# A change to a kernel

A Trainium2 kernel in raw Bass. Each change is traced through the code before it is run; then its result is given, and at the end why.

## The inputs

From the reference program:

~~~python
D_MODEL = 1024
BATCH = 1
SEQ = 512
DEPTH = 2
CTX_LEN = 256
GRID_W = 64
BLOCK = 128
WINDOW = 128
ROPE_BASE = 10000.0
EPS = 1e-6
NEG_INF = -1e30
H_A = 8
HKV_A = 2
G_A = H_A // HKV_A
HD_A = 64
SCALE_A = HD_A ** -0.5
H_B = 8
Q_LORA = 384
KV_LORA = 256
NOPE_B = 64
ROPE_B = 32
V_B = 64
SCALE_B = (NOPE_B + ROPE_B) ** -0.5
W_C = 512
CONV_K = 3
W_BRANCH = 512
IN_SIZES = (H_A * HD_A, HKV_A * HD_A, HKV_A * HD_A, W_BRANCH,
            Q_LORA, KV_LORA, ROPE_B, W_BRANCH,
            W_C, W_C, W_C, W_BRANCH,
            D_MODEL, D_MODEL, D_MODEL)
D_IN = sum(IN_SIZES)
HEAD_DIM = 64
Q_BLOCK = 128
NEG_BIG = -1e30
F_MIN = 1e-6
A_HEADS = 6
A_KV_HEADS = 2
ROPE_THETA = 10000.0
B_HEADS = 4
B_KEY_DIM = 64
B_CHUNK = 64
C_HEADS = 6
C_KV_HEADS = 2
C_BRANCHES = ((128, 1), (512, 4), (2048, 16))
D_FF = 2816
CONV_W = 3
A_W = A_HEADS * HEAD_DIM
B_W = B_HEADS * HEAD_DIM
B_K = B_HEADS * B_KEY_DIM
C_W = C_HEADS * HEAD_DIM
MIX_W = A_W + B_W + C_W
IN_W = sum(SPLITS)
def setup_inputs(seed=0):
    out = dict(first_inputs(seed))
    for name, value in second_inputs(seed + 1).items():
        if name != "x":
            out[name + "_2"] = value
    return out
def setup_inputs(seed=0):
    import zlib
    import numpy as np
    out = dict(_drawn_inputs(seed))
    spreads = {}
    factors = {'sink': 8.0,
     'g_qa': 8.0,
     'g_kva': 8.0,
     'b_ada_2': 2.681,
     'norm_g_2': 4.975,
     'a_q_norm_2': 8.0,
     'a_k_norm_2': 8.0,
     'b_out_norm_2': 8.0,
     'c_q_norm_2': 8.0,
     'c_k_norm_2': 8.0,
     'conv_b_2': 7.842}
    for name, (base, spread) in spreads.items():
        noise = np.random.default_rng([zlib.crc32(name.encode()), seed]).standard_normal(out[name].shape)
        drawn = base * np.exp(spread * noise) if base else spread * noise
        out[name] = jnp.asarray(drawn.astype(out[name].dtype))
    for name, factor in factors.items():
        out[name] = (out[name] * factor).astype(out[name].dtype)
    return out
~~~

## The kernel

This version passes the check below. Parts that the changes do not touch are left out, as marked.

~~~python
import numpy as np
import concourse.bass as bass
from concourse import mybir
from contextlib import ExitStack
F32 = mybir.dt.float32
F32R = mybir.dt.float32r
I32 = mybir.dt.int32
ALU = mybir.AluOpType
ACT = mybir.ActivationFunctionType
AX = mybir.AxisListType
P = 128
DM = 1024
KD = DM // P
SEQ = 512
CTX = 256
NT = SEQ + CTX
NXB = SEQ // P
NTB = NT // P
DEPTH = 2
EPS = 1e-6
ARENA_KB = 207
NEG = -1e30
# ... lines 23 to 27 left out
IN2 = dict(aq=0, ak=384, av=512, bq=640, bff=896, bfb=1152, bi=1408, bg=1664,
           cq=1920, ck=2304, cv=2432)
DFF = 2816
# ... lines 31 to 60 left out
    for name, key, source, start, n in rows:
# ... lines 62 to 68 left out
VECTOR_BATCHES, COLUMN = vector_rows()
VCOLS = P * len(VECTOR_BATCHES)
def rope_tables(half, theta_dim, rows):
    pos_row = np.repeat(np.arange(rows, dtype=np.float32), 64)
    pos_col = np.tile(np.arange(64, dtype=np.float32), rows)
    inv = (np.float32(10000.0) ** (-np.arange(0, theta_dim, 2, dtype=np.float32) / np.float32(theta_dim))).astype(np.float32)
    return pos_row, pos_col, inv
def constants():
    ident = np.eye(P, dtype=np.float32)
# ... lines 78 to 88 left out
    def joint(rot_dim):
        row, col, inv = rope_tables(None, rot_dim // 2, rows)
# ... lines 91 to 101 left out
    after = np.where(k <= q, 0.0, NEG).astype(np.float32)
    one = np.concatenate([ident, ones, blocks, rotation(P, 64), rot_b, prev, after,
                          np.cos(ang_a), np.sin(ang_a), np.cos(ang_b), np.sin(ang_b)], 1)
    row, col, inv = rope_tables(None, 32, rows)
# ... lines 106 to 109 left out
    count = np.zeros(d.shape, np.float64)
# ... lines 111 to 113 left out
    bias = [np.where(count > 0, -float(s) * np.abs(d) + np.log(np.maximum(count, 1)), NEG) for s in slopes]
    bias = np.concatenate(bias, 1)
# ... lines 116 to 128 left out
class Ledger:
    def __init__(self, known):
        self.known, self.events, self.count = known, {}, {}
    def up(self, sem, key=None):
        n = self.count[sem.name] = self.count.get(sem.name, 0) + 1
        if key is not None:
            assert (sem.name, key) not in self.events, (sem.name, key)
            self.events[sem.name, key] = n
        return sem, 1
    def at(self, sem, key):
        if sem.name.startswith("evacuated"):
            return self.events["use", key]
        return self.known[sem.name, key] if self.known else 1
    def slot(self, key):
        return self.events["slot", key]
def program(nc, D, out, known, stop=None):
    led = Ledger(known)
    up, at = led.up, led.at
    ctx = ExitStack()
    with ctx:
        BASE = 16544
        ctx.enter_context(nc.sbuf_tensor("arena", [P, ARENA_KB * 256], F32))
        def place(name, shape, kb, dt=F32):
            return nc.alloc_sbuf_tensor_at(name, shape, dt, offset=BASE + int(kb * 1024))
# ... lines 153 to 163 left out
        RAWK = WK + 60
        NRAW, NWS = 3, 2
        RAW = [place(f"RAW{i}", [P, 1024], RAWK + 4 * i) for i in range(NRAW)]
# ... lines 167 to 169 left out
        CK = RAWK + 34
        VEC = place("VEC", [P, VCOLS], CK)
        CK += VCOLS * 4 / 1024
        CONST = place("CONST", [P, 4 * P + 32 + 2 * P], CK)
        CK += (6 * P + 32) * 4 / 1024
        ROPE = place("ROPE", [P, 4 * SEQ], CK)
        CK += 8
        ident, ones, blockones, rot_a = (CONST[:, i * P:(i + 1) * P] for i in range(4))
        rot_b = CONST[64:96, 512:544]
        mask_prev, mask_next = CONST[:, 544:672], CONST[:, 672:800]
        cos_a, sin_a, cos_b, sin_b = (ROPE[:, i * SEQ:(i + 1) * SEQ] for i in range(4))
        ROT2 = place("ROT2", [P, P], CK); CK += .5
        SINK = place("SINK", [P, DEPTH * HEADS_A], CK); CK += .0625
        MOD1 = place("MOD1", [P, 24, 2], CK); CK += .1875
        MOD1b = place("MOD1b", [P, 24, 2], CK); CK += .1875
        MOD2 = [place(f"MOD2{i}", [P, 48], CK + .1875 * i) for i in range(2)]; CK += .375
        MOD1 = [MOD1, MOD1b]
        SCG = place("SCG", [P, KD, 2], CK); CK += .0625
        SC = place("SC", [P, 24], CK); CK += .125
        CS = place("CS", [P, 24], CK); CK += .125
        GG = place("GG", [P, KD, 2], CK); CK += .0625
# ... lines 191 to 196 stand in the diff
        rowinv = [SMALL[:, 4 + i:5 + i] for i in range(3)]
        smalls = SMALL[:, 8:64]
        YH = place("YH", [P, 4, NT], WK, F32R)
        YL = place("YL", [P, 4, NT], WK + 12, F32R)
        YTOK = place("YTOK", [P, NTB, 512], WK + 24)
        SZ = [place(f"SZ{i}", [P, NT], WK + 36 + 3 * i) for i in range(2)]
# ... lines 203 to 220 left out
        QA = place("QA", [P, 4, NT], WK)
        KA = place("KA", [P, NT], WK + 12)
# ... lines 223 to 231 left out
        VROWS = place("VROWS", [P, len(VECTOR_BATCHES) * P], WK)
        HH2 = place("HH2", [P, KD, SEQ], R0, F32R)
        HL2 = place("HL2", [P, KD, SEQ], R0 + 16, F32R)
        XH2 = place("MIXH", [P, KD, SEQ], R0 + 32, F32R)
        XL2 = place("MIXL", [P, KD, SEQ], R0 + 48, F32R)
        B0 = R0 + 64
# ... lines 238 to 242 left out
        ACC2 = place("ACC2", [P, SEQ], R0 + 128)
        RSTD2 = place("RSTD2", [P, SEQ], R0 + 130)
        Q2 = place("Q2", [P, 3, SEQ], B0)
        K2 = place("K2", [P, SEQ], B0 + 6)
        V2 = place("V2", [P, NXB, P], B0 + 8)
        Y2 = place("Y2", [P, NXB, 384], B0 + 10)
# ... lines 249 to 257 stand in the diff
        VCH2 = place("VCH2", [P, SEQ], B0 + 16)
        VCHB = [place(f"VCHB{i}", [P, SEQ], B0 + 32 + 2 * i) for i in range(2)]
        QH = place("QH", [P, 2, SEQ], B0)
        FS = place("FS", [P, 4, SEQ], B0 + 4)
        LF = place("LF", [P, 4, SEQ], B0 + 12)
        KK = place("KK", [P, 4, SEQ], B0 + 20)
        VH = place("VH", [P, NXB, 256], B0 + 28)
        QP = [place(f"QP{i}", [P, SEQ], B0 + 32 + 2 * i) for i in range(2)]
        KP = [place(f"KP{i}", [P, SEQ], B0 + 36 + 2 * i) for i in range(2)]
        DD = [place(f"DD{i}", [P, SEQ], B0 + 40 + 2 * i) for i in range(2)]
        EE = [place(f"EE{i}", [P, SEQ], B0 + 44 + 2 * i) for i in range(2)]
        DIAG = [place(f"DIAG{i}", [P, 2, SEQ], B0 + 48 + 4 * i) for i in range(2)]
# ... lines 270 to 282 left out
        product_ready = sem("product_ready")
        evacuated = [sem(f"evacuated{g}") for g in range(4)]
# ... lines 285 to 302 left out
        to_pe = sem("to_pe")
        to_pool = sem("to_pool")
        act_out = sem("act_out")
# ... lines 306 to 316 left out
        def exponentials(eng, kind, l, n):
            if kind == "c":
                eng.wait_ge(probs_ready, at(probs_ready, (kind, l, n)))
            else:
                key = (kind, l, n, "s")
                eng.wait_ge(evacuated[led.slot(key)], at(evacuated[led.slot(key)], key))
        def vec(name, key, i=0):
# ... lines 324 to 329 left out
        def attention_units(kind, l):
            got = []
# ... lines 332 to 367 left out
        def _(pe):
# ... lines 369 to 371 left out
            def open_group(key, g=None):
                if g is None:
                    g = group[0] % 4
                    group[0] += 1
                led.events["slot", key] = g
                if uses[g]:
                    pe.wait_ge(evacuated[g], uses[g])
                uses[g] += 1
                led.events["use", key] = uses[g]
                return psum[g]
            def take(key, loads):
                n = len(units)
                s = sum(1 for u in units if u[2])
                units.append((key, loads, True))
                led.events["unit", key] = n
                pe.wait_ge(w_low, s + 1)
# ... lines 388 to 396 stand in the diff
                    for i, (a, b) in enumerate(((w[0], H), (w[0], L), (w[1], H))):
                        for t0, tn in segs(T):
                            ins = nc.tensor.matmul(ps[0:width, t0:t0 + tn], a, b[:, k0 + k, t0:t0 + tn],
                                                   start=first and k == 0 and i == 0,
                                                   stop=last and k == kt - 1 and i == 2)
                return ins
            def token_major(ps, unit, kt, width, H, L, tb, off=0, stride=P):
                wh, wl = unit
                for k in range(kt):
                    w = [x[:, k * stride:k * stride + width] for x in (wh, wl)]
                    for i, (a, b) in enumerate(((H, w[0]), (H, w[1]), (L, w[0]))):
                        ins = nc.tensor.matmul(ps[:, off:off + width], a[:, k, tb * P:(tb + 1) * P], b,
# ... lines 409 to 412 left out
            def gemm1(l, name, j, col, T, width=P, new=None):
                unit = w_in1((l, name, j), l, col)
                ps = open_group((l, name, j))
                channels(ps, unit, KD, 0, width, HH, HL, T, new=new).then_inc(*up(product_ready, (l, name, j)))
# ... lines 417 to 433 left out
            def norm_sum(key, acc, T, mat=ones):
                pe.wait_ge(to_pe, at(to_pe, key))
# ... lines 436 to 439 left out
            def attention(kind, l, us, q_of, k_of, v_of, ready, piece=None):
                def scores(n):
                    h, qb, k0, nloc, nctx = us[n]
                    ready(n, "scores")
                    ps = open_group((kind, l, n, "s"), n % 2)
                    q, pieces, at_col = q_of(n), [], 0
# ... lines 446 to 453 left out
                def transposes(n):
                    h, qb, k0, nloc, nctx = us[n]
                    kb = (nloc + nctx) // P
# ... lines 457 to 462 left out
                def values(n):
                    h, qb, k0, nloc, nctx = us[n]
                    kb = (nloc + nctx) // P
# ... lines 466 to 485 left out
            def got(key):
                g = led.slot(key)
                pe.wait_ge(evacuated[g], at(evacuated[g], key))
# ... lines 489 to 507 left out
            def merge(l, b, T):
                for j in range(4):
                    gemm1(l, Z1[b], j, IN1[Z1[b]] + j * P, T)
                    if b < 2:
                        if j == 0:
                            last = len(attention_units("AB"[b], l)) - 1
# ... lines 514 to 520 left out
            def branch(l, b, T):
                for m0 in range(0, KD, 2):
                    chunk = chunk_beside(l, b, m0)
                    unit = take((l, "wb", b, m0), [("w_branch", (l * 3 + b) * 512, 4, m0 * P, 2 * P, 2 * P)])
                    for m in (m0, m0 + 1):
                        ps = open_group((l, "br", b, m))
                        channels(ps, unit, 4, (m % 2) * P, P, YH, YL, T, stride=2 * P,
                                 new=None if m else lambda k: (l, "y", b, k)).then_inc(
# ... lines 529 to 537 left out
            def first_layer(l):
# ... lines 539 to 551 left out
                unit = take((l, "wv"), [("w_kvb_v", l * 256, 2, 0, 512, 512)])
# ... lines 553 to 587 left out
                def ready(n, what):
                    h = n // per_head
                    if what == "scores" and n % per_head == 0:
                        got((l, "k", h))
                        pe.wait_ge(to_pe, at(to_pe, (l, "qb", h)))
                        if h == 0:
                            pe.wait_ge(to_pe, at(to_pe, (l, "kr")))
                    if what == "values" and n == 0:
                        for tb in range(NTB):
                            got((l, "vb", tb))
# ... lines 598 to 604 left out
                for j in range(5):
                    T_j = T if j < 4 else NT
                    if j < 4:
                        col = [IN1["qa"] + j * 64, IN1["qa"] + (j + 4) * 64]
                        unit = take((l, "qa", j), [("w_in", l * DM, KD, col[0], 64, P),
                                                   ("w_in", l * DM, KD, col[1], 64, P, 64)])
                    else:
                        unit = w_in1((l, "qa", j), l, IN1["ka"])
                    ps = open_group((l, "qa", j))
                    channels(ps, unit, KD, 0, P, HH, HL, T_j).then_inc(*up(product_ready, (l, "qa", j)))
# ... lines 615 to 625 left out
                def ready_a(n, what):
                    if n == 0 and what == "scores":
                        pe.wait_ge(to_pe, at(to_pe, (l, "qa", 4)))
# ... lines 629 to 641 left out
                for m in range(KD):
                    unit = take((l, "wo", m), [("w_o", l * DM, KD, m * P, P, P)])
                    ps = open_group((l, "o", m))
                    channels(ps, unit, KD, 0, P, MH, ML, T, new=None if m else lambda k: (l, "m", k)).then_inc(*up(product_ready, (l, "o", m)))
                    given_back((l, "wo", m))
                norm_sum((l, "post"), ACC, T)
            def rotate_a(l, j):
                got((l, "qa", j))
                ps = open_group((l, "qa_rot", j))
                nc.tensor.matmul(ps[:, 0:SEQ], rot_a, QRAW[j % 2][:, 0:SEQ], start=True, stop=True).then_inc(
                    *up(product_ready, (l, "qa_rot", j)))
            for l in range(DEPTH):
# ... lines 654 to 665 stand in the diff
                ps = open_group(("2", l, name))
                for tb in range(NXB):
# ... lines 668 to 690 stand in the diff
                          lambda n: Q2[hd(us[n][0]), us[n][0] % 3, us[n][1] * P:(us[n][1] + 1) * P],
                          lambda n, s, m: K2[hd(us[n][0]), s:s + m],
                          lambda n, tb: V2[:, tb, hd(us[n][0])], ready)
                got((a, l, len(us) - 1, "o"))
                for j in range(3):
                    ps = open_group(("2", l, a + "yT", j))
# ... lines 697 to 712 stand in the diff
                    for j in range(2):
                        gemm2(l, name, j, IN2[name] + j * P,
                              new=None if j or name != "bff" else lambda k: ("2", l, "h", 0, k))
                for j in range(2):
                    gemm2(l, "bq", j, IN2["bq"] + j * P)
                for j in range(2):
                    gemm2(l, f"bi{j}ch", 0, IN2["bi"] + j * P)
                for j in range(2):
                    gemm2(l, "bg", j, IN2["bg"] + j * P)
                    turn_values2(l, f"bi{j}", VCHB[j])
                for t in range(2):
                    for d in range(2):
                        for i in range(len(LEVELS)):
                            pe.wait_ge(to_pe, at(to_pe, ("2", l, "qp", t, d, i)))
# ... lines 727 to 735 left out
                        pe.wait_ge(to_pe, at(to_pe, ("2", l, "cross", t, d)))
# ... lines 737 to 761 left out
                pe.wait_ge(to_pe, at(to_pe, ("2", l, "otok")))
# ... lines 763 to 769 left out
            def second_layer(l):
# ... lines 771 to 774 left out
                for m in range(KD):
                    unit = take(("2", l, "wout", m), [("w_out_2", l * DM, KD, m * P, P, P)])
                    ps = open_group(("2", l, "out", m))
                    channels(ps, unit, KD, 0, P, XH2, XL2, SEQ, new=None if m else lambda k: mixed_key(l, k)).then_inc(
# ... lines 779 to 781 left out
                for j in range(KF):
                    for s in range(2):
                        unit = take(("2", l, "up", j, s), [("w_up_2", l * DM, KD, s * DFF + j * P, P, P)])
                        ps = open_group(("2", l, "up", j, s))
                        channels(ps, unit, KD, 0, P, HH2, HL2, SEQ,
                                 new=None if j or s else lambda k: ("2", l, "h", 1, k)).then_inc(
                            *up(product_ready, ("2", l, "up", j, s)))
                        given_back(("2", l, "up", j, s))
                for m in range(KD):
                    ps = open_group(("2", l, "down", m))
                    for i, (k0, kt) in enumerate(((0, 8), (8, 8), (16, 6))):
                        unit = take(("2", l, "down", m, i), [("w_down_2", l * DFF + k0 * P, kt, m * P, P, P)])
                        ins = channels(ps, unit, kt, 0, P, FH, FL, SEQ, k0=k0, first=i == 0, last=i == 2,
                                       new=None if m else lambda k: ("2", l, "f", k))
# ... lines 796 to 820 left out
        def _(sp):
# ... lines 822 to 830 left out
            for b, batch in enumerate(VECTOR_BATCHES):
                for used, source, start, n in batch:
                    dst = VROWS[used:used + n, b * P:(b + 1) * P]
# ... lines 834 to 838 left out
            for n, (key, loads, split) in enumerate(units):
# ... lines 840 to 844 left out
                for load in loads:
                    source, row0, kt, col, width, stride = load[:6]
                    off = load[6] if len(load) > 6 else 0
                    dst = RAW[n % NRAW][:, off:off + (kt - 1) * stride + width] if width == stride else \
                        RAW[n % NRAW][:, 0:kt * stride]
                    if width == stride:
                        dst = dst.rearrange("p (k c) -> p k c", k=kt)
                    else:
                        dst = dst.rearrange("p (k c) -> p k c", k=kt)[:, :, off:off + width]
# ... lines 854 to 882 left out
        for n, (key, loads, split) in enumerate(units):
# ... lines 884 to 893 left out
        def _(act):
# ... lines 895 to 904 left out
            def ready(key):
                act.wait_ge(product_ready, at(product_ready, key))
                return psum[led.slot(key)]
            def freed(key):
                return up(evacuated[led.slot(key)], key)
# ... lines 910 to 952 left out
            def attention(kind, l, us, width, dve_turns):
# ... lines 954 to 957 left out
                for n in range(N + 1):
                    if n < N:
                        h, qb, k0, nloc, nctx = us[n]
# ... lines 961 to 972 left out
            def evac_t(kind, l, us, n):
                h, qb, k0, nloc, nctx = us[n]
# ... lines 975 to 1009 left out
            def first_layer(l):
# ... lines 1011 to 1018 left out
                for j in range(6):
# ... lines 1020 to 1026 left out
                    else:
                        A(KR[64:96, :], ps[64:96, 0:NT], ACT.Copy).then_inc(*freed(key))
                ahead((l, "wv"), 0)
                own = lambda key: (lambda i: act.wait_ge(evacuated[led.slot((l, key, i))],
# ... lines 1031 to 1037 left out
                for tb in range(NTB):
# ... lines 1039 to 1042 left out
                    A(VB[:, tb, :], ps[:, 0:512], ACT.Copy).then_inc(*freed(key))
# ... lines 1044 to 1048 left out
                A(VCH[:, :], ps[:, 0:NT], ACT.Copy).then_inc(*freed(key))
                for j in range(5):
# ... lines 1051 to 1054 left out
                    if j >= 2:
                        act.wait_ge(to_pe, at(to_pe, (l, "qa", j - 2)))
                    A(QRAW[j % 2][:, 0:Tj], ps[:, 0:Tj], ACT.Copy, scale=0.125 if j < 4 else 1.0).then_inc(*freed(key))
                    if j == 0:
                        key = (l, "va")
                        ps = ready(key)
                        A(VA[:, :, :].rearrange("p b v -> p (b v)"), ps[:, 0:NT], ACT.Copy).then_inc(*freed(key))
                attention("A", l, attention_units("A", l), 0, (0, 1))
                merge(l, 0, T)
                for j in range(4):
# ... lines 1065 to 1067 left out
                    if j:
                        act.wait_ge(evacuated[led.slot((l, "uc", j - 1))],
                                    at(evacuated[led.slot((l, "uc", j - 1))], (l, "uc", j - 1)))
                    A(CU[:, 0:T], ps[:, 0:T], ACT.Copy).then_inc(*freed(key))
# ... lines 1072 to 1075 left out
                for m in range(KD):
# ... lines 1077 to 1079 left out
                    A(OUT[:, m, 0:T], ps[:, 0:T], ACT.Copy).then_inc(*freed(key))
                norm((l, "post"), [OUT[:, m, 0:T] for m in range(KD)], SQ, T, DM, RSTD,
                     lambda m: act.wait_ge(evacuated[led.slot((l, "o", m))], at(evacuated[led.slot((l, "o", m))], (l, "o", m))))
# ... lines 1083 to 1086 left out
            def norm2(l, i):
# ... lines 1088 to 1093 left out
                for k in range(KD):
                    high(("2", l, "h", i, k), HH2[:, k, :], SEQ)
            def heads2(l, a):
                key = ("2", l, a + "vch", 0)
                ahead(key)
                ps = ready(key)
                A(VCH2[:, :], ps[:, 0:SEQ], ACT.Copy).then_inc(*freed(key))
                for j in range(4):
                    key = ("2", l, a + "q", j)
# ... lines 1103 to 1114 stand in the diff
                        key = ("2", l, a + "v")
                        ps = ready(key)
                        A(V2[:, :, :].rearrange("p b v -> p (b v)"), ps[:, 0:SEQ], ACT.Copy).then_inc(*freed(key))
                root2(l, a, 3)
                attention(a, l, [(h, qb, 0, SEQ, 0) for h in range(HEADS_2) for qb in range(NXB)], 0,
                          (0, 1) if a == "c" else (1, 2))
                for j in range(3):
# ... lines 1122 to 1131 stand in the diff
                    key = ("2", l, name, j)
                    ahead(key)
                    ps = ready(key)
                    A(FS[:, n, :], ps[:, 0:SEQ], ACT.Sigmoid).then_inc(*freed(key))
                for j in range(2):
                    key = ("2", l, "bq", j)
                    ahead(key)
                    ps = ready(key)
                    A(QH[:, j, :], ps[:, 0:SEQ], ACT.Copy).then_inc(*freed(key))
                for j in range(2):
# ... lines 1142 to 1144 left out
                    A(VCHB[j][:, :], ps[:, 0:SEQ], ACT.Copy).then_inc(*freed(key))
                for j in range(2):
# ... lines 1147 to 1152 left out
                    A(VH[:, :, j * P:(j + 1) * P], ps[:, 0:SEQ].rearrange("p (b v) -> p b v", v=P), ACT.Copy).then_inc(
                        *freed(key))
                for n in range(4):
                    act.wait_ge(to_act, at(to_act, ("2", l, "f", n)))
                    A(LF[:, n, :], FS[:, n, :], ACT.Ln).then_inc(*up(act_out, ("2", l, "lf", n)))
                for t in range(2):
                    for d in range(2):
                        n = 2 * d + t
                        for i in range(len(LEVELS)):
                            act.wait_ge(to_act, at(to_act, ("2", l, "dd", t, d, i)))
                            if i == 0:
                                sign = 1.0 if d == 0 else -1.0
                                A(EE[0][:, :], DD[0][:, :], ACT.Exp, scale=sign).then_inc(
                                    *up(act_out, ("2", l, "ee", t, d, "q")))
                                A(EE[1][:, :], DD[0][:, :], ACT.Exp, scale=-sign).then_inc(
                                    *up(act_out, ("2", l, "ee", t, d, 0)))
                            else:
                                e = (i + 1) % 2
                                if i != 2:
                                    act.wait_ge(to_pe, at(to_pe, ("2", l, "qp", t, d, max(i - 2, 0))))
                                if i >= 2:
                                    act.wait_ge(pool_out, at(pool_out, ("2", l, "kp", t, d, i - 2)))
                                A(EE[e][:, :], DD[i % 2][:, :], ACT.Exp, scale=-1.0).then_inc(
                                    *up(act_out, ("2", l, "ee", t, d, i)))
                        act.wait_ge(to_act, at(to_act, ("2", l, "dx", t, d)))
                        A(EE[0][:, :], PREF(n), ACT.Exp).then_inc(*up(act_out, ("2", l, "ex", t, d, 0)))
                        A(EE[1][:, :], DD[1][:, :], ACT.Exp, scale=-1.0).then_inc(*up(act_out, ("2", l, "ex", t, d, 1)))
# ... lines 1180 to 1182 left out
                A(smalls[:, 24:40], smalls[:, 24:40], ACT.Sqrt, bias=epsb[:, 0:1], scale=1.0 / 64).then_inc(
# ... lines 1184 to 1186 left out
            def second_layer(l):
# ... lines 1188 to 1194 left out
                for j in range(KF):
                    for s in range(2):
# ... lines 1197 to 1203 left out
                        A(U[:, :], ps[:, 0:SEQ], ACT.Identity, bias=vec("conv_b", l, c),
                          scale=vec("conv2", (l, 1), c)).then_inc(*up(act_out, ("2", l, "u", j, s)))
# ... lines 1206 to 1222 left out
        def _(pool):
# ... lines 1224 to 1289 left out
            def recurrence(l):
# ... lines 1291 to 1297 left out
                for t in range(2):
                    for d in range(2):
                        n = 2 * d + t
                        for i in range(len(LEVELS)):
                            pool.wait_ge(act_out, at(act_out, ("2", l, "ee", t, d, i)))
# ... lines 1303 to 1338 left out
        def _(dve):
            V = nc.vector
            def ready(key):
                dve.wait_ge(product_ready, at(product_ready, key))
                return psum[led.slot(key)]
            def freed(key):
                return up(evacuated[led.slot(key)], key)
            def own(key):
                dve.wait_ge(evacuated[led.slot(key)], at(evacuated[led.slot(key)], key))
            def step(ins, key=None):
                s, _ = up(dve_step, key)
                ins.then_inc(s, 1)
                dve.wait_ge(s, led.count[s.name])
# ... lines 1352 to 1361 left out
            def norm(key, tiles, sq, acc, rstd, T):
                for i in range(tiles):
                    dve.wait_ge(act_out, at(act_out, (key, "sq", i)))
                    if i == 0:
                        step(V.tensor_copy(acc[:, 0:T], sq[0][:, 0:T]), (key, "add", 0))
                    elif i < tiles - 1:
                        step(V.tensor_tensor(acc[:, 0:T], acc[:, 0:T], sq[i % 2][:, 0:T], ALU.add), (key, "add", i))
                    else:
                        V.tensor_tensor(acc[:, 0:T], acc[:, 0:T], sq[i % 2][:, 0:T], ALU.add).then_inc(
                            *up(to_pe, key))
# ... lines 1372 to 1378 stand in the diff
                ps = ready(key)
                V.tensor_copy(VEC[:, b * P:(b + 1) * P], ps[:, 0:P]).then_inc(*freed(key))
                own(key)
            raw = VEC[:, COLUMN["b_lb", 0]:COLUMN["b_lb", 0] + 8].rearrange("p (d l t) -> p d l t", d=2, l=2)
            lb = LB[:, 0:8].rearrange("p (d l t) -> p d l t", d=2, l=2)
# ... lines 1384 to 1388 left out
            dve.wait_ge(act_out, at(act_out, "lb_exp"))
# ... lines 1390 to 1400 left out
            def modulation_rows(chunk, rows, slot):
                for k in rows:
# ... lines 1403 to 1413 left out
                    dve.wait_ge(dve_step, led.count[dve_step.name])
                    dve.wait_ge(mod_summed, led.count[mod_summed.name])
            def modulation_biases(chunk):
# ... lines 1417 to 1419 left out
                for v in range(len(vectors_of(chunk))):
                    dst = MOD1[l][:, c * per:(c + 1) * per, v] if name == "mod1" else \
                        MOD2[l][:, c * per:(c + 1) * per]
                    col = COLUMN["b_mod" if name == "mod1" else "b_ada", l] + c * per
# ... lines 1424 to 1429 left out
                dve.wait_ge(dve_step, led.count[dve_step.name])
            dve.wait_ge(act_out, at(act_out, "silu_c"))
# ... lines 1432 to 1436 left out
            def attention(kind, l, us, width, dve_turns, y_of):
# ... lines 1438 to 1440 left out
                for n in range(N + 2):
                    if n < N:
                        h, qb, k0, nloc, nctx = us[n]
# ... lines 1444 to 1494 left out
            def rotate_a(l, j):
                T = tokens(l) if j < 4 else NT
                dst = QA[:, j, :] if j < 4 else KA[:, :]
# ... lines 1498 to 1515 left out
            def gates(l, b, T):
                for m in range(KD):
# ... lines 1518 to 1526 left out
                    first = b == 1
# ... lines 1528 to 1541 left out
            def first_layer(l):
# ... lines 1543 to 1584 left out
                V.tensor_copy(KB[1][64:96, :], KR[64:96, :]).then_inc(*up(to_pe, (l, "kr")))
# ... lines 1586 to 1597 left out
                for j in range(4):
# ... lines 1599 to 1626 left out
                    dve.wait_ge(split_value, led.count[split_value.name])
# ... lines 1628 to 1636 left out
            for l in range(DEPTH):
                first_layer(l)
                if stop == ("first", l):
                    break
            def norm2(l, i):
                norm(("2", l, "n", i), KD, SQ2, ACC2, RSTD2, SEQ)
                for k in range(KD):
                    step(V.tensor_scalar(SC[:, k:k + 1], MOD2[l][:, 24 * i + KD + k:24 * i + KD + k + 1], 1.0,
                                         vec("norm2", l, KD * i + k), ALU.add, ALU.mult))
                for k in range(KD):
                    key = ("2", l, "h", i, k)
                    gv = value(key)
                    step(V.tensor_tensor(gv[:, 0:SEQ], XT[:, k, 0:SEQ], RSTD2[:, :], ALU.mult))
# ... lines 1650 to 1679 stand in the diff
                    dve.wait_ge(bias_in, 16 * (l + 1))
                attention(a, l, us, 0, (0, 1) if a == "c" else (1, 2),
                          lambda u: Y2[:, u[1], u[0] * 64:u[0] * 64 + 64])
                for j in range(3):
                    key = ("2", l, a + "yT", j)
# ... lines 1685 to 1688 left out
            def distances(l, t, d, i):
# ... lines 1690 to 1693 left out
                if i >= 2:
                    dve.wait_ge(act_out, at(act_out, ("2", l, "ee", t, d, i - 2)))
# ... lines 1696 to 1703 left out
            def decayed_queries(l, t, d, i):
                if i == 0:
                    dve.wait_ge(act_out, at(act_out, ("2", l, "ee", t, d, "q")))
                    e = EE[0]
                else:
                    dve.wait_ge(act_out, at(act_out, ("2", l, "ee", t, d, i)))
# ... lines 1710 to 1730 left out
            def recurrence(l):
# ... lines 1732 to 1734 left out
                for n in range(4):
# ... lines 1736 to 1739 left out
                    dve.wait_ge(to_act, led.count[to_act.name])
                    V.tensor_scalar(KK[:, n, :], f, -1.0, 1.0, ALU.mult, ALU.add).then_inc(*up(to_pool, ("2", l, "kk", n)))
                    dve.wait_ge(to_pool, led.count[to_pool.name])
                for n in range(4):
                    dve.wait_ge(act_out, at(act_out, ("2", l, "lf", n)))
# ... lines 1745 to 1752 left out
                for t in range(2):
# ... lines 1754 to 1792 left out
                    for h in range(2):
                        key = ("2", l, "pv", t, h)
                        ps = ready(key)
                        col = (2 * t + h) * 64
# ... lines 1797 to 1886 left out
~~~

## The check

Each version is built for the chip and then run in the instruction-level simulator with its race detector on. The run must end, and the outputs must be finite and agree with the reference within bounds. A version can fail by a data race, a semaphore race, a deadlock, NaN or inf, wrong values, a read of memory that it has not written, or a refusal by the build. The simulator fills memory that was never written with NaN and refuses most reads of bytes that still belong to an earlier tile. The race detector takes semaphore waits and drains, with what follows from them, as order. Queue order serves between TensorE's matmuls and transposes, except in the row-tile case below; on another engine it does not order a compute instruction's write after an earlier compute instruction's read, whatever the distance. It also counts as data races, when nothing orders them, two engines on one PSUM bank and 32-partition quadrant, reads included; two matmuls from different row tiles of one tiling mode into one bank and quadrant; and two Pool instructions in which different Q7 cores both read or both write the same 16 partitions, the cores being counted from each operand's start partition. A wait on an engine's compute instruction covers its earlier compute instructions. Most reads of SBUF or PSUM bytes last written under another tensor's name are refused, padding included.

## Change 1, to the kernel above

~~~diff
--- before.py
+++ after.py
@@ -191,6 +191,8 @@
         LB = place("LB", [P, 32], CK); CK += .125
         SMALL = place("SMALL", [P, 64], CK); CK += .25
         epsb = place("epsb", [P, 8], CK); CK += .0625
+        HROOT = place("HROOT", [P, 32], CK); CK += .125
+        HINV = place("HINV", [P, 32], CK); CK += .125
         assert CK <= ARENA_KB, CK
         nmax = [SMALL[:, i:i + 1] for i in range(2)]
         rowsum = [SMALL[:, 2 + i:3 + i] for i in range(2)]
@@ -249,9 +251,8 @@
         P2 = [place(f"P2{i}", [P, SEQ], B0 + 16 + 2 * i) for i in range(2)]
         PT2 = [place(f"PT2{i}", [P, SEQ], B0 + 20 + 2 * i) for i in range(2)]
         S2 = [place(f"S2{i}", [P, SEQ], B0 + 24 + 2 * i) for i in range(2)]
-        QR2 = [place(f"QR2{i}", [P, SEQ], B0 + 28 + 2 * i) for i in range(2)]
+        QR2 = [place(f"QR2{i}", [P, SEQ], B0 + kb) for i, kb in enumerate((28, 30, 36, 38))]
         SS2 = [place(f"SS2{i}", [P, SEQ], B0 + 32 + 2 * i) for i in range(2)]
-        RS2 = [place(f"RS2{i}", [P, SEQ], B0 + 36 + 2 * i) for i in range(2)]
         TA2 = place("TA2", [P, SEQ], B0 + 40)
         TB2 = place("TB2", [P, SEQ], B0 + 42)
         CBIAS = place("CBIAS", [P, HEADS_2 * 896], B0 + 44)
@@ -388,9 +389,12 @@
                 return WH[s % NWS], WL[s % NWS]
             def given_back(key):
                 led.events["unit_used", key] = led.count[product_ready.name]
-            def channels(ps, unit, kt, c0, width, H, L, T, k0=0, first=True, last=True, stride=P, new=None):
+            def channels(ps, unit, kt, c0, width, H, L, T, k0=0, first=True, last=True, stride=P, new=None,
+                         midway=None):
                 wh, wl = unit
                 for k in range(kt):
+                    if midway is not None and k == kt // 2:
+                        midway()
                     if new is not None:
                         pe.wait_ge(split_low, at(split_low, new(k0 + k)))
                     w = [x[:, k * stride + c0:k * stride + c0 + width] for x in (wh, wl)]
@@ -654,12 +658,13 @@
                 first_layer(l)
                 if stop == ("first", l):
                     break
-            def gemm2(l, name, j, col, pieces=None, new=None):
+            def gemm2(l, name, j, col, pieces=None, new=None, midway=None):
                 loads = [("w_in_2", l * DM, KD, col, P, P)] if pieces is None else \
                     [("w_in_2", l * DM, KD, c, 64, P, 64 * i) for i, c in enumerate(pieces)]
                 unit = take(("2", l, name, j), loads)
                 ps = open_group(("2", l, name, j))
-                channels(ps, unit, KD, 0, P, HH2, HL2, SEQ, new=new).then_inc(*up(product_ready, ("2", l, name, j)))
+                channels(ps, unit, KD, 0, P, HH2, HL2, SEQ, new=new, midway=midway).then_inc(
+                    *up(product_ready, ("2", l, name, j)))
                 given_back(("2", l, name, j))
             def turn_values2(l, name, src):
                 got(("2", l, name + "ch", 0))
@@ -668,23 +673,32 @@
                     ins = nc.tensor.transpose(ps[:, tb * P:(tb + 1) * P], src[:, tb * P:(tb + 1) * P], ident)
                 ins.then_inc(*up(product_ready, ("2", l, name)))
             def heads2(l, a):
+                def midway(j):
+                    if j == 0:
+                        turn_values2(l, a + "v", VCH2)
+                    else:
+                        head_sums(l, a, j - 1)
+                    if j >= 2:
+                        rotate2(l, a, j - 2)
                 gemm2(l, a + "vch", 0, IN2[a + "v"])
                 for j in range(4):
                     if j < 3:
-                        gemm2(l, a + "q", j, None, [IN2[a + "q"] + j * 64, IN2[a + "q"] + (j + 3) * 64])
+                        gemm2(l, a + "q", j, None, [IN2[a + "q"] + j * 64, IN2[a + "q"] + (j + 3) * 64],
+                              midway=lambda: midway(j))
                     else:
-                        gemm2(l, a + "q", j, IN2[a + "k"])
+                        gemm2(l, a + "q", j, IN2[a + "k"], midway=lambda: midway(j))
                     if j:
-                        norm_rotate(l, a, j - 1)
-                    else:
-                        turn_values2(l, a + "v", VCH2)
-                norm_rotate(l, a, 3)
+                        spread_inverse(l, a, j - 1)
+                head_sums(l, a, 3)
+                rotate2(l, a, 2)
+                spread_inverse(l, a, 3)
+                rotate2(l, a, 3)
                 us = [(h, qb, 0, SEQ, 0) for h in range(HEADS_2) for qb in range(NXB)]
                 def hd(h):
                     return slice(64 * (h // 3), 64 * (h // 3) + 64)
                 def ready(n, what):
                     if n == 0 and what == "scores":
-                        pe.wait_ge(to_pe, at(to_pe, ("2", l, a, 3)))
+                        heads_ready(l, a)
                     if n == 0 and what == "values":
                         got(("2", l, a + "v"))
                 attention(a, l, us,
@@ -697,16 +711,33 @@
                     for tb in range(NXB):
                         ins = nc.tensor.transpose(ps[:, tb * P:(tb + 1) * P], Y2[:, tb, j * P:(j + 1) * P], ident)
                     ins.then_inc(*up(product_ready, ("2", l, a + "yT", j)))
-            def norm_rotate(l, a, j):
+            def heads_ready(l, a):
+                if a == "a":
+                    pe.wait_ge(to_pe, at(to_pe, ("2", l, a, 3)))
+                else:
+                    got(("2", l, a, 3, "spread"))
+            def head_sums(l, a, j):
                 pe.wait_ge(act_out, at(act_out, ("2", l, a, j, "sq")))
                 ps = open_group(("2", l, a, j, "sum"))
-                nc.tensor.matmul(ps[:, 0:SEQ], blockones, SS2[j % 2][:, :], start=True, stop=True).then_inc(
-                    *up(product_ready, ("2", l, a, j, "sum")))
+                for tb in range(NXB):
+                    ins = nc.tensor.matmul(ps[:, 2 * tb:2 * tb + 2], SS2[j % 2][:, tb * P:(tb + 1) * P],
+                                           blockones[:, 0:P:64], start=True, stop=True)
+                ins.then_inc(*up(product_ready, ("2", l, a, j, "sum")))
+            def spread_inverse(l, a, j):
+                pe.wait_ge(to_pe, at(to_pe, ("2", l, a, j, "inv")))
+                ps = open_group(("2", l, a, j, "spread"))
+                for tb in range(NXB):
+                    for h in range(2):
+                        c = 8 * j + 2 * tb + h
+                        ins = nc.tensor.matmul(ps[64 * h:64 * h + 64, tb * P:(tb + 1) * P],
+                                               HINV[:, c:c + 1].to_broadcast([P, 64]), ident, start=True, stop=True)
+                ins.then_inc(*up(product_ready, ("2", l, a, j, "spread")))
+            def rotate2(l, a, j):
                 if a == "a":
-                    pe.wait_ge(to_pe, at(to_pe, ("2", l, a, j, "n")))
+                    got(("2", l, a, j, "spread"))
                     pe.wait_ge(const2_in, 32)
                     ps = open_group(("2", l, a, j, "rot"))
-                    nc.tensor.matmul(ps[:, 0:SEQ], ROT2[:, :], QR2[j % 2][:, :], start=True, stop=True).then_inc(
+                    nc.tensor.matmul(ps[:, 0:SEQ], ROT2[:, :], QR2[j][:, :], start=True, stop=True).then_inc(
                         *up(product_ready, ("2", l, a, j, "rot")))
             def recurrence(l):
                 for name in ("bff", "bfb"):
@@ -1103,12 +1134,9 @@
                     ahead(key)
                     ps = ready(key)
                     if j >= 2:
-                        act.wait_ge(to_pe, at(to_pe, ("2", l, a, j - 2)))
-                    A(QR2[j % 2][:, :], ps[:, 0:SEQ], ACT.Copy).then_inc(*freed(key))
-                    act.wait_ge(evacuated[led.slot(key)], at(evacuated[led.slot(key)], key))
-                    if j >= 2:
                         act.wait_ge(product_ready, at(product_ready, ("2", l, a, j - 2, "sum")))
-                    A(SS2[j % 2][:, :], QR2[j % 2][:, :], ACT.Square).then_inc(*up(act_out, ("2", l, a, j, "sq")))
+                    A(SS2[j % 2][:, :], ps[:, 0:SEQ], ACT.Square).then_inc(*up(act_out, ("2", l, a, j, "sq")))
+                    A(QR2[j][:, :], ps[:, 0:SEQ], ACT.Copy).then_inc(*freed(key))
                     if j:
                         root2(l, a, j - 1)
                     else:
@@ -1122,10 +1150,9 @@
                     high(("2", l, "mix", a, j), XH2[:, (0 if a == "a" else 5) + j, :], SEQ, ("2", l, a + "yT", j))
             def root2(l, a, j):
                 key = ("2", l, a, j, "sum")
-                if j >= 2:
-                    act.wait_ge(to_pe, at(to_pe, ("2", l, a, j - 2)))
                 ps = ready(key)
-                A(RS2[j % 2][:, :], ps[:, 0:SEQ], ACT.Sqrt, bias=epsb[:, 0:1], scale=1.0 / 64).then_inc(*freed(key))
+                scale, bias = (1.0, epsb[:, 1:2]) if j < 3 else (1.0 / 64, epsb[:, 0:1])
+                A(HROOT[:, 8 * j:8 * j + 8], ps[:, 0:8], ACT.Sqrt, bias=bias, scale=scale).then_inc(*freed(key))
             def recurrence(l):
                 for n in range(4):
                     name, j = (("bff", "bfb")[n // 2], n % 2)
@@ -1372,7 +1399,8 @@
                         dve.wait_ge(to_pe, led.count[to_pe.name])
                 own(key)
                 step(V.reciprocal(rstd[:, 0:T], rstd[:, 0:T]))
-            step(V.memset(epsb[:, :], EPS), "eps")
+            step(V.memset(epsb[:, :], EPS))
+            step(V.memset(epsb[:, 1:2], 64 * EPS), "eps")
             step(V.memset(SMALL[:, :], 0.0))
             for b in range(len(VECTOR_BATCHES)):
                 key = ("vec", b)
@@ -1650,30 +1678,35 @@
                     V.tensor_scalar(gv[:, 0:SEQ], gv[:, 0:SEQ], SC[:, k:k + 1],
                                     MOD2[l][:, 24 * i + k:24 * i + k + 1], ALU.mult, ALU.add).then_inc(*valued(key))
             def heads2(l, a):
+                def inverse(j):
+                    own(("2", l, a, j, "sum"))
+                    V.reciprocal(HINV[:, 8 * j:8 * j + 8], HROOT[:, 8 * j:8 * j + 8]).then_inc(
+                        *up(to_pe, ("2", l, a, j, "inv")))
+                inverse(0)
                 for j in range(4):
+                    if j < 3:
+                        inverse(j + 1)
                     dst = Q2[:, j, :] if j < 3 else K2[:, :]
                     gain = vec(f"{a}_q_norm_2" if j < 3 else f"{a}_k_norm_2", l)
-                    key = ("2", l, a, j, "sum")
                     own(("2", l, a + "q", j))
-                    own(key)
-                    rs = RS2[j % 2]
-                    step(V.reciprocal(rs[:, :], rs[:, :]))
-                    if j < 3:
-                        step(V.tensor_scalar(rs[:, :], rs[:, :], 0.125, None, ALU.mult))
+                    key = ("2", l, a, j, "spread")
+                    ps = ready(key)
                     if a == "a":
-                        V.scalar_tensor_tensor(QR2[j % 2][:, :], QR2[j % 2][:, :], gain, rs[:, :], ALU.mult,
-                                               ALU.mult).then_inc(*up(to_pe, ("2", l, a, j, "n")))
-                        dve.wait_ge(to_pe, led.count[to_pe.name])
+                        V.scalar_tensor_tensor(QR2[j][:, :], QR2[j][:, :], gain, ps[:, 0:SEQ], ALU.mult,
+                                               ALU.mult).then_inc(*freed(key))
+                        own(key)
+                        step(V.tensor_tensor(TA2[:, :], QR2[j][:, :], ROPE[:, 0:SEQ], ALU.mult))
                         dve.wait_ge(const2_in, 32)
                         key = ("2", l, a, j, "rot")
                         ps = ready(key)
-                        step(V.tensor_tensor(TA2[:, :], QR2[j % 2][:, :], ROPE[:, 0:SEQ], ALU.mult))
                         V.tensor_tensor(TB2[:, :], ps[:, 0:SEQ], ROPE[:, SEQ:2 * SEQ], ALU.mult).then_inc(*freed(key))
                         own(key)
                         V.tensor_tensor(dst, TA2[:, :], TB2[:, :], ALU.add).then_inc(*up(to_pe, ("2", l, a, j)))
                     else:
-                        V.scalar_tensor_tensor(dst, QR2[j % 2][:, :], gain, rs[:, :], ALU.mult,
-                                               ALU.mult).then_inc(*up(to_pe, ("2", l, a, j)))
+                        V.scalar_tensor_tensor(dst, QR2[j][:, :], gain, ps[:, 0:SEQ], ALU.mult,
+                                               ALU.mult).then_inc(*freed(key))
+                        own(key)
+                if a == "a":
                     dve.wait_ge(to_pe, led.count[to_pe.name])
                 us = [(h, qb, 0, SEQ, 0) for h in range(HEADS_2) for qb in range(NXB)]
                 if a == "c":
~~~

### Trace

1. The diff in order:
 - HROOT and HINV, [P,32] each, take .25 KB more of CK.
 - QR2 becomes four buffers at B0+28, 30, 36, 38. RS2 (36, 38) goes.
 - `channels` and `gemm2` get a `midway` call at k == 4.
 - PE `heads2` now issues head sums and rotations inside a projection, and spreads between projections.
 - `norm_rotate` splits into `head_sums`, `spread_inverse` and `rotate2`. `heads_ready` is new.
 - ACT squares straight from PSUM, then copies to QR2[j]. `root2` writes 8 columns of HROOT.
 - DVE sets epsb column 1 to 64*EPS. `inverse(j)` fills HINV, and the scaling reads the spread from PSUM.

2. Placement. Each buffer is SEQ*4 = 2 KiB. QR2 covers 28-32 and 36-40, SS2 32-36, and TA2 starts at 40, so nothing overlaps. The CK total cannot be formed, because WK and the rows that size VCOLS lie in omitted lines; growth is 0.25 KB. HROOT is written by ACT before DVE reads it, and HINV by DVE before PE reads it.

3. Do the head sums have the right shape? `SS2[:, tb*P:...]` is stationary (K=128 channels, M=128 tokens), and `blockones[:, 0:P:64]` moves two columns. The output goes to columns 2*tb and 2*tb+1, which for tb 0..3 fills 0..7. `root2` reads `ps[:, 0:8]`. The columns are disjoint and each matmul completes alone, so a later `start` clears bits but not data, as the Trainium skill's PSUM page says. This closes.

4. Is the arithmetic right? For j<3, sqrt(sum + 64*EPS) = 8*sqrt(mean + EPS), whose reciprocal carries the old 0.125. For j=3 it is sqrt(sum/64 + EPS). The second memset of epsb follows a `step` wait and carries the key "eps". Values agree.

5. Spread: c = 8j+2tb+h, with j=3, tb=3, h=1 giving 31, inside 32 columns. K = 128 tokens, M = 64, and the identity moves, so out[m,t] = HINV[t,c]. The outputs start at partition 0 or 64, which are column tiles of the same row tile. The DVE op takes one PSUM input (`ps`) plus SBUF QR2 and gain, which is legal.

6. SS2 reuse: j=2 waits for product_ready of sum 0 before the Square overwrites SS2[0]. Square comes before Copy on ACT, and only Copy frees the group, so a wait on Copy covers both reads of the bank. Each QR2[j] is written once per call, which replaces the removed wait on j-2.

7. Is `lambda: midway(j)` bound correctly? It is called during the same `gemm2`, so j is current. `channels` returns the last projection matmul, and `up` is evaluated after `channels`, so ledger numbers follow PE order: sum j-1 before q j.

8. PE order in branch "a", slots relative to the first:
 - vch slot 0.
 - q0 slot 1, with v transposes slot 2 midway.
 - q1 slot 3, with sum0 slot 0 midway, then spread0 slot 1.
 - q2 slot 2. At k=4 come sum1 slot 3, then `rotate2(l, a, 0)`, then the remaining k=4..7 of q2, and only then product_ready for q2.
 - spread1, then q3 with sum2 and rot1 midway, and so on.

9. First trips against the other engines. At j=0 ACT squares and copies q0, then copies v. At j=1 it waits for q1, squares, copies, and runs `root2(l, a, 0)`; sum0 was issued within q1, so this proceeds. DVE `inverse(0)` waits for sum0's evacuation, writes HINV 0:8 and raises "inv" 0. PE gets past `spread_inverse(0)`. Nothing blocks yet.

10. Middle trip: who lets q2 finish? Inside q2, `rotate2(l, a, 0)` runs `got(("2", l, a, j, "spread"))` with j=0. That needs the DVE `scalar_tensor_tensor(QR2[0], ..., ps)` with `freed(key)`. PE executes its queue in order, so the second half of q2 sits behind this wait.

11. What does DVE do before that instruction? After `inverse(0)` the loop enters j=0, and the first statement is `if j < 3: inverse(j + 1)`. `inverse(1)` begins with `own(("2", l, a, 1, "sum"))`, which waits for sum1's use of slot 3 to be evacuated. Only after that do `own(q0)`, `ready(spread0)` and the multiply come.

12. Who evacuates sum1? Only ACT `root2(l, a, 1)`. It is called under `if j:` with j=2, after `ps = ready(key)` for q2, the Square and the Copy. `ready` waits for product_ready of q2. Could an earlier count satisfy it? The ledger gives q2 the number after sum1 and rot0: sum1's `up` comes first in `midway`, rot0's second, q2's last. The semaphore cannot reach it while PE stands in `got`.
 Could slot 3 already be at the needed count? Its previous use was q1, one lower, and PE reopened it for sum1 with its own number, so no.

13. The chain closes on itself: PE in q2 waits for DVE to consume spread0; DVE waits in `inverse(1)` for ACT's root of sum1; ACT waits for q2's product; PE cannot finish q2. No omitted line can issue these out of order, since all three orders are printed.

14. Branch "c": `rotate2` does nothing when a is not "a", so q2 completes there, and ACT reaches `root2(1)`. `heads_ready` waits for spread 3's evacuation, which covers DVE's earlier writes of Q2. That branch has no such cycle.

15. Weighing. Shapes, values, buffers and operands hold up as far as printed. The omitted CK total is a small risk at the build. The cycle in branch "a" does not depend on timing: it should be met in the first second-layer call of `heads2` with "a", at the third projection. The forecast is a deadlock.

Verdict before the run: it deadlocks (chance of passing: 3 in 100).

### Result

The version deadlocked.

~~~text
DeadlockException: Deadlock detected!
simulate(): machine quiescent with 6 timeline(s) still parked — deadlock:
  Core 0: ACT waits for PE, PE waits for ACT.
  Core 0: ACT is stuck at I-21407 (EventSemaphore, just before kernel.py:1138): product_ready (Sem100) is 869 and must be >= 871. PE I-11041 (Matmult, kernel.py:740) would add 1, but comes 1 instruction after I-11040, where PE is stuck; 581 more instructions would add to it.
  Core 0: PE is stuck at I-11040 (EventSemaphore, just before kernel.py:740): evacuated1 (Sem102) is 166 and must be >= 167. ACT I-21426 (Activation, kernel.py:998) would add 1, but comes 13 instructions after I-21407, where ACT is stuck; 112 more instructions would add to it.
  Core 0: DVE is stuck at I-29294 (Reciprocal, kernel.py:1683): evacuated3 (Sem104) is 288 and must be >= 289. ACT I-21411 (Activation, kernel.py:1155) would add 1, but comes 3 instructions after I-21407, where ACT is stuck; 160 more instructions would add to it.
  Core 0: PL is stuck at I-24128 (EventSemaphore, just before kernel.py:1257): w_high (Sem108) is 193 and must be >= 194. ACT I-21414 (Activation, kernel.py:934) would add 1, but comes 5 instructions after I-21407, where ACT is stuck; 176 more instructions would add to it.
  Core 0: SP is stuck at I-18618 (DMACopy, kernel.py:893): w_low (Sem109) is 193 and must be >= 194. PL I-24129 (TensorTensor, kernel.py:1257) would add 1, but comes 1 instruction after I-24128, where PL is stuck; 176 more instructions would add to it.
~~~

## Trying a fix

Steps 10 to 13 found it. ACT's 871 is q2, behind sum1 (869) and rot0 (870); PE's `evacuated1` 167 is spread0, and DVE's `evacuated3` 289 is sum1. `inverse(j + 1)` must follow the scaling of j. PE's line names a later ACT increment; the counted one is DVE's.

~~~diff
--- before.py
+++ after.py
@@ -1685,6 +1685,4 @@
                 inverse(0)
                 for j in range(4):
-                    if j < 3:
-                        inverse(j + 1)
                     dst = Q2[:, j, :] if j < 3 else K2[:, :]
                     gain = vec(f"{a}_q_norm_2" if j < 3 else f"{a}_k_norm_2", l)
@@ -1707,4 +1705,6 @@
                                                ALU.mult).then_inc(*freed(key))
                         own(key)
+                    if j < 3:
+                        inverse(j + 1)
                 if a == "a":
                     dve.wait_ge(to_pe, led.count[to_pe.name])
~~~

DVE now scales with spread0 and takes rot0 before it needs the root of sum1, so q2 finishes and ACT reaches that root. Trips 1 and 2 follow the same order, and sum3 precedes rot2, so the tail closes too. In branch "c" the group slots also come free in time. TA2 stays guarded, since `own(key)` on the next scaling covers the earlier add. What remains is a fault further on that the deadlock hid, in unprinted lines. Chance of passing: 88 in 100.

The patched version passed the check.

The pass confirms that the wait cycle is gone; the patched version was not run on a chip. The patch cures the fault. It gives up taking inverse j+1 early, in branch "c" too, where nothing blocked. "`inverse(j + 1)` must follow the scaling of j" is too strong: sum3 precedes `rotate2(l, a, 2)`, so `inverse(3)` need not. By the code, running `root2` ahead of `ready(key)` in ACT's `heads2` is another place.

## Why change 1 failed

The rule that decides the case is that a blocking wait on PE holds back every later matmul, so q2's completion signal comes after whatever DVE and ACT must do for the `got` in its middle. It comes from the printed waits and from the Trainium skill's tensor-engine page, by which matmuls start and complete in program order. Before the change, `norm_rotate(l, a, j - 1)` came after the whole projection. A chip would hang too.

The trace in hindsight. The forecast was right, for the real cause; steps 8 and 10 to 13 decided it. Step 2 is false in "so nothing overlaps": KP0 and KP1 also sit at B0+36 and B0+38, the bytes of QR2[2] and QR2[3]. RS2 stood there before, so the sharing is not new. Step 6 is false in "Each QR2[j] is written once per call": ACT's Copy writes it once, but in branch "a" DVE's `scalar_tensor_tensor` writes `QR2[j]` again in place. The wait on j-2 can still go, because no later ACT copy of the same call reuses that buffer. The pass of the patched version settles the doubt on the CK total of step 2, since the patch adds no buffer, and the check accepts the arithmetic and spread layout of steps 3 to 5.

To carry over. When PE work that waits on other engines is moved into the middle of a projection, list what each of those engines must finish first, and check that none of it needs that projection's own completion signal.
